# A change to a kernel

A Trainium2 kernel in Tile. Each change is traced through the code before it is run; then its result is given, and at the end why.

## The inputs

From the reference program:

~~~python
D_MODEL = 1024
BATCH = 1
SEQ = 256
DEPTH = 2
CHUNK = 64
N_MIXERS = 2
N_A_LAYERS = (DEPTH + 1) // 2
N_B_LAYERS = DEPTH // 2
N_VRES = max(N_B_LAYERS - 1, 0)
PLE_DIM = 256
D_FF = 2816
RMS_EPS = 1e-6
GMLP_BLOCK = 128
GMLP_WIDTH = 2 * D_MODEL
GMLP_GROUPS = 8
GMLP_GROUP_DIM = GMLP_WIDTH // GMLP_GROUPS
LN_EPS = 1e-5
RWKV_HEAD_DIM = 64
RWKV_HEADS = D_MODEL // RWKV_HEAD_DIM
DECAY_LORA = 64
AAA_LORA = 64
MV_LORA = 32
GATE_LORA = 160
GN_EPS = 64e-5
kernel_name = "hybrid_gmlp_rwkv7_macaron_trunk"
_drawn_inputs = setup_inputs
def setup_inputs(seed: int = 0) -> dict:
    key = jax.random.key(seed)
    ks = iter(jax.random.split(key, 40))
    f32 = jnp.float32
    def nrm(shape, scale):
        return jax.random.normal(next(ks), shape, f32) * scale
    def gain(shape):
        return 1.0 + nrm(shape, 0.05)
    D, E2, E = D_MODEL, 2 * GMLP_WIDTH, GMLP_WIDTH
    NA, NB = N_A_LAYERS, N_B_LAYERS
    return {
        "x": nrm((BATCH, SEQ, D), 1.0),
        "p": nrm((DEPTH, BATCH, SEQ, PLE_DIM), 1.0),
        "norm_g": gain((DEPTH, 8, D)),
        "ffn_w13": nrm((DEPTH, 2, D, 2 * D_FF), D ** -0.5),
        "ffn_w2": nrm((DEPTH, 2, D_FF, D), D_FF ** -0.5),
        "ple_w_gate": nrm((DEPTH, D, D), D ** -0.5),
        "ple_w_proj": nrm((DEPTH, PLE_DIM, D), PLE_DIM ** -0.5),
        "a_w_in": nrm((NA, D, E2), D ** -0.5),
        "a_b_in": nrm((NA, E2), 0.02),
        "a_v_gain": gain((NA, E)),
        "a_w_s": nrm((NA, GMLP_GROUPS, GMLP_BLOCK, GMLP_BLOCK), GMLP_BLOCK ** -0.5),
        "a_b_s": gain((NA, GMLP_GROUPS, GMLP_BLOCK)),
        "a_w_out": nrm((NA, E, D), E ** -0.5),
        "b_mu": jax.random.uniform(next(ks), (NB, 6, D), f32),
        "b_w_in": nrm((NB, 3, D, D), D ** -0.5),
        "b_w0": nrm((NB, D), 0.5),
        "b_w1": nrm((NB, D, DECAY_LORA), D ** -0.5),
        "b_w2": nrm((NB, DECAY_LORA, D), DECAY_LORA ** -0.5),
        "b_a0": nrm((NB, D), 0.1),
        "b_a1": nrm((NB, D, AAA_LORA), D ** -0.5),
        "b_a2": nrm((NB, AAA_LORA, D), AAA_LORA ** -0.5),
        "b_g1": nrm((NB, D, GATE_LORA), D ** -0.5),
        "b_g2": nrm((NB, GATE_LORA, D), GATE_LORA ** -0.5),
        "b_k_k": 0.85 + nrm((NB, D), 0.05),
        "b_k_a": gain((NB, D)),
        "b_r_k": nrm((NB, RWKV_HEADS, RWKV_HEAD_DIM), 0.1),
        "b_lnx": jnp.stack([gain((NB, D)), nrm((NB, D), 0.02)], axis=1),
        "b_w_out": nrm((NB, D, D), D ** -0.5),
        "b_v0": nrm((N_VRES, D), 0.1),
        "b_v1": nrm((N_VRES, D, MV_LORA), D ** -0.5),
        "b_v2": nrm((N_VRES, MV_LORA, D), MV_LORA ** -0.5),
    }
def setup_inputs(seed=0):
    import zlib
    import numpy as np
    out = dict(_drawn_inputs(seed))
    spreads = {}
    factors = {'a_b_in': 2.809, 'b_a0': 2.734, 'b_k_k': 8.0}
    for name, (base, spread) in spreads.items():
        noise = np.random.default_rng([zlib.crc32(name.encode()), seed]).standard_normal(out[name].shape)
        drawn = base * np.exp(spread * noise) if base else spread * noise
        out[name] = __import__('jax').numpy.asarray(drawn.astype(out[name].dtype))
    for name, factor in factors.items():
        out[name] = (out[name] * factor).astype(out[name].dtype)
    return out
~~~

## The kernel

This version passes the check below. Parts that the changes do not touch are left out, as marked.

~~~python
from collections import deque
from contextlib import ExitStack
import numpy as np
import concourse.bass as bass
import concourse.tile as tile
from concourse import mybir
F32 = mybir.dt.float32
F32R = mybir.dt.float32r
AF = mybir.ActivationFunctionType
ALU = mybir.AluOpType
AX = mybir.AxisListType
D = 1024
T = 256
NB = 2
KT = 8
DFF = 2816
FC = 11
H = 16
N = 64
NCH = 4
PLE = 256
DECAY = float(np.exp(-0.5))
CMID = 0.5 * DECAY
def _fit(fn, deg):
    n = deg + 1
    x = 0.5 + 0.5 * np.cos(np.pi * (np.arange(n) + 0.5) / n)
    return [float(c) for c in np.linalg.solve(np.vander(x, n, increasing=True), fn(x))]
CE = _fit(lambda q: np.cosh(CMID * np.sqrt(q)), 3)
CO = _fit(lambda q: np.sinh(CMID * np.sqrt(q)) / np.sqrt(q), 2)
SE, SO = CE[3] ** 0.5, CO[2] ** 0.5
BE, BO = CE[2] / (2 * SE), CO[1] / (2 * SO)
KE, KO = CE[1] - BE * BE, CO[0] - BO * BO
class Trunk:
    NSLOT = 20
    def __init__(self, ctx, tc, io):
# ... lines 36 to 39 left out
        ep = lambda name, bufs=1, **k: ctx.enter_context(tc.tile_pool(name=name, bufs=bufs, **k))
# ... lines 41 to 49 left out
        self.banks = deque(f"P{i}" for i in range(8))
# ... lines 51 to 58 left out
        self.lpool = 0
        self.rn = [None, None]
        self.pq = {}
    def slot(self, name, dt=F32):
        tag = self.free.popleft()
        self.uid += 1
        t = self.slots.tile([128, 2048], dt, name=f"{name}_{self.uid}", tag=tag)
        self.held[id(t)] = (tag, t)
        return t
    def drop(self, *ts):
        for t in ts:
            self.free.append(self.held.pop(id(t))[0])
    def bank(self, name):
        tag = self.banks.popleft()
        self.uid += 1
        t = self.pp.tile([128, 512], F32, name=f"{name}_{self.uid}", tag=tag)
        self.held[id(t)] = (tag, t)
        return t
    def unbank(self, *ts):
        for t in ts:
            self.banks.append(self.held.pop(id(t))[0])
    def small(self, cols, name, bufs=2, dt=F32):
        return self.sp.tile([128, cols], dt, name=name, tag=name, bufs=bufs)
    def emit_dma(self):
        i = self.n_dma
        src, p, n = self.units[i]
        t = self.rawp.tile([128, 1024], F32, name="raw", tag="raw")
        self.nc.sync.dma_start(t[:p, :n], src)
        self.raw[i] = t
        self.n_dma += 1
# ... lines 89 to 97 left out
        eng = self.nc.gpsimd if self.lpool and i % self.lpool == 0 else self.nc.vector
# ... lines 99 to 103 left out
    def pump(self, k, reserve=0, ahead=12):
        while k > 0 and self.n_split < len(self.units) and len(self.free) > reserve \
                and len(self.hl) < ahead:
            self.emit_split()
            k -= 1
    def need(self, i):
        while self.n_split <= i:
            self.emit_split()
        return self.hl[i][1], self.hl[i][2]
    def release(self, i):
        self.drop(self.hl.pop(i)[0])
    def mm3(self, out, lh, ll, rh, rl, start, stop):
        mm = self.nc.tensor.matmul
        mm(out, lhsT=lh, rhs=rh, start=start, stop=False)
        mm(out, lhsT=ll, rhs=rh, start=False, stop=False)
        mm(out, lhsT=lh, rhs=rl, start=False, stop=stop)
    def setup(self):
        nc, io = self.nc, self.io
        c = lambda cols, name, dt=F32: self.cp.tile([128, cols], dt, name=name, tag=name)
# ... lines 123 to 127 left out
        for b in range(NB):
            self.h[b] = hs[:, b * D:(b + 1) * D]
            for q in range(2):
                sl = slice(q * 512, (q + 1) * 512)
                nc.sync.dma_start(self.h[b][:, sl], io["x"][b * 128:(b + 1) * 128, sl])
                if b == 0 and q == 0:
                    nc.sync.dma_start(self.gT, io["gT"])
            if b == 0:
                while self.n_dma < min(4, len(self.units)):
                    self.emit_dma()
        self.mhalf = c(16, "mhalf")
        nc.vector.memset(self.mhalf, -0.5)
        self.ones = c(128, "ones")
        nc.vector.memset(self.ones, 1.0)
        nc.scalar.activation(self.small(1, "pre", 1), self.ones[:, 0:1], AF.Silu)
    def store(self, b, lo, hi):
        self.nc.sync.dma_start(self.io["out"][b * 128:(b + 1) * 128, lo:hi], self.h[b][:, lo:hi])
    def gain_tile(self, row):
        g = self.gp.tile([128, D], F32, name="gbc", tag="gbc")
        self.nc.sync.dma_start(g, row.partition_broadcast(128))
        return g
    def rsqrt_sum(self, name, a, eps, b=None):
        nc = self.nc
        r = self.small(1, name, 4)
        if b is None:
            nc.gpsimd.tensor_scalar(r, a, eps, None, op0=ALU.add)
        else:
            nc.gpsimd.tensor_scalar(r, a, b, eps, op0=ALU.add, op1=ALU.add)
        nc.gpsimd.tensor_tensor(r, r, self.mhalf[:, 0:1], op=ALU.pow)
        return r
    def sq_sum(self, src, scale, acc):
        n = src.shape[-1]
        j = self.sp.tile([128, 512], F32, name="junk", tag="junk", bufs=1)
        self.nc.scalar.activation(j[:, :n], src, AF.Square, scale=scale, accum_out=acc)
    def post_norm(self, b, halves, g, half_step):
        nc = self.nc
        f = 2.0 if half_step else 1.0
        ss = self.small(2, "ss", 4)
        for k in range(2):
            self.sq_sum(halves[k], f / 32.0, ss[:, k:k + 1])
        r = self.rsqrt_sum("rpost", ss[:, 0:1], f * f * 1e-6, ss[:, 1:2])
        for k in range(2):
            sl = slice(k * 512, (k + 1) * 512)
            tmp = self.small(512, "pn", 3)
            nc.vector.scalar_tensor_tensor(tmp, halves[k], r, g[:, sl], op0=ALU.mult, op1=ALU.mult)
            nc.vector.tensor_tensor(self.h[b][:, sl], self.h[b][:, sl], tmp, op=ALU.add)
        self.pre_norm(b)
    def pre_norm(self, b):
        if self.last:
            return
        ss = self.small(2, "ssp", 4)
        for k in range(2):
            self.sq_sum(self.h[b][:, k * 512:(k + 1) * 512], 1.0 / 32.0, ss[:, k:k + 1])
        self.rn[b] = self.rsqrt_sum("rpre", ss[:, 0:1], 1e-6, ss[:, 1:2])
    def transpose_split(self, src, dst, gcol=None, nkt=KT):
        nc = self.nc
        for k0 in range(0, nkt, 4):
            n = min(4, nkt - k0)
            ps = self.bank("tr")
            for k in range(n):
                nc.tensor.transpose(ps[:, k * 128:(k + 1) * 128], src[:, (k0 + k) * 128:(k0 + k + 1) * 128], self.ident)
            if gcol is None:
                v = ps[:, :n * 128].rearrange("p (k t) -> p k t", t=128)
                hi, lo = (d[:, k0:k0 + n, :] for d in dst)
                done = nc.scalar.copy(hi, v), nc.vector.tensor_tensor(lo, v, hi.bitcast(F32), op=ALU.subtract)
            else:
                for k in range(n):
                    v = ps[:, k * 128:(k + 1) * 128]
                    gc = self.gT[:, gcol * 8 + k0 + k:gcol * 8 + k0 + k + 1]
                    hi, lo = (d[:, k0 + k, :] for d in dst)
                    done = (nc.scalar.activation(hi, v, AF.Copy, scale=gc),
                            nc.vector.scalar_tensor_tensor(lo, v, gc, hi.bitcast(F32), op0=ALU.mult, op1=ALU.subtract))
            self.unbank(ps)
        return done
    def xslots(self):
        t = [self.slot("xT", F32R) for _ in range(2)]
        v = [q.rearrange("p (k t) -> p k t", t=T) for q in t]
        return t, [[q[:, :, b * 128:(b + 1) * 128] for q in v] for b in range(NB)]
    def ffn_units(self, f):
# ... lines 207 to 211 left out
        def put(d, c, l):
            d[c] = base + len(u)
            u.extend(l)
        put(at13, 0, w13(0))
        put(at13, 1, w13(1))
        for c in range(2, FC):
            put(at13, c, w13(c))
            put(at2, c - 2, w2(c - 2))
        put(at2, FC - 2, w2(FC - 2))
        put(at2, FC - 1, w2(FC - 1))
        self.units.extend(u)
        return at13, at2
    def ffn(self, l, j, at, filler=None):
# ... lines 225 to 229 left out
        acc = {}
        def start(b):
            if b == 0:
                q, v = self.xslots()
                xs.extend(q)
                xT.extend(v)
            self.transpose_split(self.h[b], xT[b], gcol)
            if self.rn[b] is None:
                self.pre_norm(b)
            rstd[b] = self.rn[b]
# ... lines 240 to 243 left out
        hv = lambda c: ring[c % 4 // 2][:, c % 2]
        xv = [q.rearrange("p (k t) -> p k t", t=T) for q in xs]
        hc_of = {}
        def A(c, b, mid=None):
            ps = self.bank("mm")
            for u in range(4):
                if u == 3 and mid:
                    mid(1)
                wh, wl = self.need(at13[c] + u)
                for q in range(2):
                    k = 2 * u + q
                    sl = slice(q * 512, (q + 1) * 512)
                    self.mm3(ps, xT[b][0][:, k, :], xT[b][1][:, k, :], wh[:, sl], wl[:, sl], k == 0, k == KT - 1)
                if b == 1:
                    self.release(at13[c] + u)
            sg = self.small(256, "k1", 6)
            hc = self.small(256, "k1", 6)
            nc.scalar.activation(sg, ps[:, :256], AF.Silu, scale=rstd[b])
            nc.vector.scalar_tensor_tensor(hc, ps[:, 256:], rstd[b], sg, op0=ALU.mult, op1=ALU.mult)
            self.unbank(ps)
            hc_of[c, b] = hc
        def TR(c, b):
            v = hv(c)[:, :, :, b * 128:(b + 1) * 128]
            self.transpose_split(hc_of.pop((c, b)), (v[:, 0], v[:, 1]), None, 2)
        def rows():
            ps = self.bank("rb")
            for b in range(NB):
                d = self.small(256, "k1", 6)
                nc.vector.tensor_scalar(d[:, :128], self.ident, rstd[b], None, op0=ALU.mult)
                nc.tensor.matmul(ps[:, b * 128:(b + 1) * 128], lhsT=self.ones, rhs=d[:, :128], start=True, stop=True)
            r = self.small(256, "yc", 4)
            nc.scalar.copy(r, ps[:, :T])
            self.unbank(ps)
            return r
        def AT(c):
            ps = [self.bank("mm") for _ in range(2)]
            for u in range(4):
                wh, wl = self.need(at13[c] + u)
                for q in range(2):
                    k = 2 * u + q
                    for j in range(2):
                        for i in range(2):
                            sl = slice(q * 512 + i * 256 + j * 128, q * 512 + i * 256 + j * 128 + 128)
                            self.mm3(ps[j][:, i * T:(i + 1) * T], wh[:, sl], wl[:, sl], xv[0][:, k, :], xv[1][:, k, :],
                                     k == 0 and i == 0, k == KT - 1 and i == 1)
                self.release(at13[c] + u)
                if u % 2:
                    self.pump(1, self.room)
            for j in range(2):
                z = self.small(512, "pn", 3)
                sg = self.small(256, "k1", 6)
                nc.vector.tensor_tensor(z.rearrange("p (i t) -> p i t", i=2), ps[j].rearrange("p (i t) -> p i t", i=2),
                                        rbc.unsqueeze(1).to_broadcast([128, 2, T]), op=ALU.mult)
                self.unbank(ps[j])
                nc.scalar.activation(sg, z[:, :T], AF.Silu)
                nc.vector.tensor_tensor(sg, sg, z[:, T:], op=ALU.mult)
                hi, lo = hv(c)[:, 0, j, :], hv(c)[:, 1, j, :]
                nc.scalar.copy(hi, sg)
                nc.vector.tensor_tensor(lo, sg, hi.bitcast(F32), op=ALU.subtract)
        def Dn(c, b):
            if b not in acc:
                acc[b] = [self.bank("acc") for _ in range(2)]
            v = hv(c)[:, :, :, b * 128:(b + 1) * 128]
            for k in range(2):
                wh, wl = self.need(at2[c] + k)
                for n in range(2):
                    sl = slice(n * 512, (n + 1) * 512)
                    self.mm3(acc[b][n], v[:, 0, k, :], v[:, 1, k, :], wh[:, sl], wl[:, sl],
                             c == 0 and k == 0, c == FC - 1 and k == 1)
                if b == 1:
                    self.release(at2[c] + k)
        P = lambda k: self.pump(k, self.room)
        A(0, 0); P(2); A(1, 0, start); P(1)
        g = self.gain_tile(self.io["norm_g"][l, 1 + 4 * j:2 + 4 * j, :])
        TR(0, 0)
        A(0, 1); P(2); TR(1, 0)
        rbc = rows()
        A(1, 1); P(2); TR(0, 1)
        for c in range(2, FC):
            AT(c); P(1)
            if c == 2:
                TR(1, 1)
            if c < FC - 1:
                Dn(c - 2, 0); P(2)
                Dn(c - 2, 1); P(1)
        self.drop(*xs)
        Dn(FC - 3, 0)
        Dn(FC - 2, 0)
        Dn(FC - 1, 0)
        self.post_norm(0, acc[0], g, True)
        self.unbank(*acc[0])
        P(2)
        Dn(FC - 3, 1)
        P(2)
        Dn(FC - 2, 1)
        P(2)
        nxt(0)
        Dn(FC - 1, 1)
        self.drop(*rs)
        if filler is not None:
            filler()
        self.post_norm(1, acc[1], g, True)
        self.unbank(*acc[1])
        yield
    def ple_units(self, l):
        io = self.io
        base = len(self.units)
        for k in range(2):
            self.units.append((io["wp"][l, k * 128:(k + 1) * 128, :], 128, D))
        at = len(self.units)
        for k in range(KT):
            self.units.append((io["wg"][l, k * 128:(k + 1) * 128, :], 128, D))
        return base, at
    def ple_load(self, l):
        nc = self.nc
        pT = self.slot("pT", F32R)
        pr = self.rawp.tile([128, 1024], F32, name="raw", tag="raw")[:, :512]
        nc.sync.dma_start(pr, self.io["pT"][l])
        nc.scalar.copy(pT[:, :512], pr)
        nc.vector.tensor_tensor(pT[:, 512:1024], pr, pT[:, :512].bitcast(F32), op=ALU.subtract)
        return pT
    def ple_proj(self, l, base):
        nc = self.nc
        pT = self.ple_load(l)
        v = pT[:, :1024].rearrange("p (s k t) -> p s k t", s=2, k=2)
        q = self.slot("pq")
        for b in range(NB):
            for n in range(2):
                sl = slice(n * 512, (n + 1) * 512)
                ps = self.bank("pp")
                for k in range(2):
                    wh, wl = self.need(base + k)
                    ts = slice(b * 128, (b + 1) * 128)
                    self.mm3(ps, v[:, 0, k, ts], v[:, 1, k, ts], wh[:, sl], wl[:, sl], k == 0, k == 1)
                nc.scalar.copy(q[:, b * D + n * 512:b * D + (n + 1) * 512], ps)
                self.unbank(ps)
        for k in range(2):
            self.release(base + k)
        self.drop(pT)
        self.pq[l] = q
    def ple(self, l, base):
        nc = self.nc
        xs, xT, rstd = [], [], [None, None]
        def start(b):
            if b == 0:
                q, v = self.xslots()
                xs.extend(q)
                xT.extend(v)
            rstd[b] = self.rn[b]
            self.transpose_split(self.h[b], xT[b], l * 8 + 6)
# ... lines 394 to 397 left out
        def G(b):
            ps = [self.bank("gate") for _ in range(2)]
            for k in range(KT):
                wh, wl = self.need(base + k)
                for n in range(2):
                    sl = slice(n * 512, (n + 1) * 512)
# ... lines 404 to 414 left out
        def E(b, ps):
            hv = []
            for n in range(2):
                gt = self.small(512, "pn", 3)
                nc.scalar.activation(gt, ps[n], AF.Sigmoid, scale=rstd[b])
                qv = q[:, b * D + n * 512:b * D + (n + 1) * 512]
                nc.vector.tensor_tensor(qv, qv, gt, op=ALU.mult)
                hv.append(qv)
            self.unbank(*ps)
            self.post_norm(b, hv, g, False)
# ... lines 425 to 469 left out
        order = [4, 5, 6, 7, 0, 1]
        at, out = {}, {}
        def put(d, c, l):
            d[c] = len(self.units)
            self.units.extend(l)
# ... lines 475 to 485 left out
    def gmlp(self, plan):
        nc, io = self.nc, self.io
        at, out = plan
        xs, xT, rstd = [], [], [None, None]
        def start(b):
            if b == 0:
                q, v = self.xslots()
                xs.extend(q)
                xT.extend(v)
            rstd[b] = self.rn[b]
            self.transpose_split(self.h[b], xT[b], 2)
# ... lines 497 to 507 left out
        bs = self.sp.tile([128, 8], F32, name="bsT", tag="bsT", bufs=1)
# ... lines 509 to 513 left out
        bias, ut, yT, acc = {}, {}, {}, {}
        vH, vL = [None, None], [None, None]
        def Z(c, b, dst, mid=None):
            if c not in bias:
                bias[c] = self.sp.tile([128, 512], F32, name="bin", tag="pn", bufs=3)
# ... lines 519 to 533 left out
        def V(c, b, mid=None):
            d = vn[b][:, (c - 4) * 512:(c - 3) * 512]
            Z(c, b, d, mid)
            nc.vector.bn_stats(stats[b][:, (c - 4) * 6:(c - 3) * 6], d)
        def LN(b, c):
# ... lines 539 to 545 left out
            if (c, "g") not in bias:
                bias[c, "g"] = self.sp.tile([128, 512], F32, name="vg", tag="pn", bufs=3)
# ... lines 548 to 553 left out
        def U(c, b):
            ut[c, b] = us[b][:, c * 512:(c + 1) * 512]
            Z(c, b, ut[c, b])
        def S(c, b):
            ps = self.bank("s")
            for q in range(2):
                gq = 2 * c + q
                sl = slice(gq * 256, (gq + 1) * 256)
                self.mm3(ps[:, q * 256:(q + 1) * 256], wsv[:, 0, gq, :], wsv[:, 1, gq, :], vH[b][:, sl], vL[b][:, sl], True, True)
            u = ut[c, b]
            for q in range(2):
                sl = slice(q * 256, (q + 1) * 256)
                nc.vector.scalar_tensor_tensor(u[:, sl], ps[:, sl], bs[:, 2 * c + q:2 * c + q + 1], u[:, sl], op0=ALU.add, op1=ALU.mult)
            self.unbank(ps)
        def TR(c, b):
            if c not in yT:
                yT[c] = self.slot("yT", F32R)
            v = yv(c, b)
            self.transpose_split(ut[c, b], (v[:, 0], v[:, 1]), None, 4)
        def yv(c, b):
            return yT[c][:, b * 1024:(b + 1) * 1024].rearrange("p (s k t) -> p s k t", s=2, t=128)
        def Dn(c, b):
            if b not in acc:
                acc[b] = [self.bank("acc") for _ in range(2)]
            v = yv(c, b)
            for k in range(4):
                wh, wl = self.need(out[c] + k)
                for n in range(2):
                    sl = slice(n * 512, (n + 1) * 512)
                    self.mm3(acc[b][n], v[:, 0, k, :], v[:, 1, k, :], wh[:, sl], wl[:, sl],
                             c == 0 and k == 0, c == 3 and k == 3)
                if b == 1:
                    self.release(out[c] + k)
                    self.pump(1)
                    if c == 3 and k == 1:
                        nxt(0)
            if b == 1:
                self.drop(yT.pop(c))
        P = self.pump
        V(4, 0); P(2); V(5, 0, start); P(1)
# ... lines 594 to 596 left out
        V(7, 0); P(2); V(7, 1); P(2)
        LN(0, 0); LN(1, 0)
        us.extend(self.slot("u") for _ in range(NB))
        U(0, 0); P(1); LN(0, 1); U(0, 1); P(1); LN(1, 1)
        U(1, 0); P(1); LN(0, 2); LN(1, 2); U(1, 1); P(1); LN(0, 3); LN(1, 3)
        self.drop(*vn)
        S(0, 0); S(0, 1)
        U(2, 0); P(2); TR(0, 0); U(2, 1); P(2); TR(0, 1)
        S(1, 0); S(1, 1)
        Dn(0, 0); P(2); Dn(0, 1)
        U(3, 0); P(2); TR(1, 0); U(3, 1); P(2); TR(1, 1)
        S(2, 0); S(2, 1)
        self.drop(*xs)
        Dn(1, 0); P(2); Dn(1, 1)
        TR(2, 0)
        S(3, 0); S(3, 1)
        Dn(2, 0)
        TR(3, 0)
        Dn(3, 0)
        TR(2, 1); TR(3, 1)
        self.drop(*vH, *vL, *us, ws)
        self.post_norm(0, acc[0], g, False)
        self.unbank(*acc[0])
        Dn(2, 1); P(2); Dn(3, 1)
        self.post_norm(1, acc[1], g, False)
        self.unbank(*acc[1])
        yield
    def rwkv_units(self):
        io = self.io
        at = {}
        def put(n, l):
            at[n] = len(self.units)
            self.units.extend(l)
        rows = lambda n: [(io["wrkv"][n, k * 128:(k + 1) * 128, :], 128, D) for k in range(KT)]
        put("k", rows(1))
        put("l1", [(io["w1a1"], 128, 1024)])
        put("l2", [(io["w2a2"], 128, 1024)])
        put("r", rows(0))
        put("v", rows(2))
        put("g1", [(io["g1"][q], 128, 640) for q in range(2)])
        put("g2", [(io["g2"][0:128, :], 128, D), (io["g2"][128:160, :], 32, D)])
        put("o", [(io["bwout"][k * 128:(k + 1) * 128, :], 128, D) for k in range(KT)])
        return at
    def rwkv(self, at):
        nc, io = self.nc, self.io
        mm = nc.tensor.matmul
        V, S, G = nc.vector, nc.scalar, nc.gpsimd
        cp, dp = self.rcp, self.rdp
        ct = lambda cols, name, dt=F32: cp.tile([128, cols], dt, name=name, tag=name)
        P = lambda k, res: self.pump(k, res)
        g8 = lambda t: t.rearrange("p (m t) -> p m t", t=T)
        EV, OD = slice(0, 64), slice(64, 128)
        half = (EV, OD)
        X = {}
        mu = lambda n, k: X["chT"][:, n * 8 + k:n * 8 + k + 1]
        vec = lambda n: X["chT"][:, 48 + n * 8:56 + n * 8]
        place = {1: 0, 3: 4, 4: 0, 0: 4, 2: 0, 5: 4}
        def xent(n, i):
            i += place[n]
            return X["xr"][i // 2][:, (i % 2) * 1024:(i % 2 + 1) * 1024].rearrange("p (s k t) -> p s k t", s=2, k=2)
        def xprod(n, pr, lo=0, hi=T, eng=None):
            tv = self.small(512, "pn", 3).rearrange("p (k t) -> p k t", k=2)[:, :, lo:hi]
            x = xent(n, pr)
            hv, dv = g8(X["hnT"]), g8(X["dxT"])
            for q in range(2):
                k = 2 * pr + q
                V.scalar_tensor_tensor(tv[:, q], dv[:, k, lo:hi], mu(n, k), hv[:, k, lo:hi], op0=ALU.mult, op1=ALU.add)
            S.copy(x[:, 0, :, lo:hi], tv)
            xlow()
            pend.append((eng or V, x[:, 1, :, lo:hi], tv, x[:, 0, :, lo:hi]))
        pend = []
        L = {}
        def behind(*names):
            c = ExitStack()
            for n in names:
                c.enter_context(self.tc.issue_after(L[n].ins))
            return c
        def xlow():
            while pend:
                eng, xl, tv, xh = pend.pop()
                i = eng.tensor_tensor(xl, tv, xh.bitcast(F32), op=ALU.subtract)
                if eng is V:
                    L["x"] = i
# ... lines 680 to 710 left out
        self.lpool = 2
        chT, hsel, mk, hnT, dxT, xr = (X[n] for n in ("chT", "hsel", "mk", "hnT", "dxT", "xr"))
        w0h = ct(16, "w0h")
# ... lines 714 to 747 left out
        def knorm(b, ps):
# ... lines 749 to 751 left out
            for q in range(2):
                V.tensor_tensor(kkn[:, q * 512:(q + 1) * 512], ps[q], kkbc[:, q * 512:(q + 1) * 512], op=ALU.mult)
                j = self.sp.tile([128, 512], F32, name="junk", tag="junk", bufs=1)
# ... lines 755 to 760 left out
        def kscale(b):
            k3 = kb[b][:, D:].rearrange("p (h t) -> p h t", t=64)
            G.tensor_tensor(k3, k3, ks[b].unsqueeze(2).to_broadcast([128, 16, 64]), op=ALU.mult)
        def ktr(b):
            for i, dst in enumerate((g8(kT), g8(kk))):
                for q in range(2):
                    ps = self.bank("tr")
                    for k in range(4):
                        o = i * D + (4 * q + k) * 128
                        nc.tensor.transpose(ps[:, k * 128:(k + 1) * 128], kb[b][:, o:o + 128], self.ident)
                    (S.copy if i or not b else V.tensor_copy)(dst[:, 4 * q:4 * q + 4, b * 128:(b + 1) * 128], ps.rearrange("p (k t) -> p k t", t=128))
                    self.unbank(ps)
            self.drop(kb[b])
# ... lines 774 to 779 left out
        kT, kk = self.slot("kT"), self.slot("kk")
# ... lines 781 to 783 left out
        wh, wl = self.need(at["l1"])
# ... lines 785 to 803 left out
        tw, av = self.slot("tw"), self.slot("a")
        wh, wl = self.need(at["l2"])
# ... lines 806 to 810 left out
        def low(j, g):
# ... lines 812 to 816 left out
            for q in range(2):
                m = 2 * g + q
                if j == 0:
                    S.activation(g8(tw)[:, m], ps[:, q * T:(q + 1) * T], AF.Tanh, bias=w0h[:, m:m + 1], scale=0.5)
                else:
                    S.activation(g8(av)[:, m], ps[:, q * T:(q + 1) * T], AF.Sigmoid, bias=vec(1)[:, m:m + 1])
            self.unbank(ps)
        q2, eo = self.slot("q2"), self.slot("eo")
        def scan(d, o):
            V.tensor_copy(hd(zt), hd(d))
            V.memset(hd(d), 0.0)
            V.tensor_tensor_scan(o, d, zt, 0.0, op0=ALU.mult, op1=ALU.add)
        def poly(i):
            sl = slice(i * 1024, (i + 1) * 1024)
            t, q, e, o = tw[:, sl], q2[:, sl], eo[:, :1024], eo[:, 1024:]
            return [
                lambda: S.activation(q, t, AF.Square),
                lambda: S.activation(e, q, AF.Square, scale=SE, bias=cb[:, 0:1]),
                lambda: S.activation(o, q, AF.Square, scale=SO, bias=cb[:, 1:2]),
                lambda: V.scalar_tensor_tensor(e, e, KE, q, op0=ALU.add, op1=ALU.mult),
                lambda: L.update(p=V.scalar_tensor_tensor(o, o, KO, t, op0=ALU.add, op1=ALU.mult)),
                lambda: V.scalar_tensor_tensor(q, e, CE[0], o, op0=ALU.add, op1=ALU.subtract),
                lambda: V.scalar_tensor_tensor(e, e, CE[0], o, op0=ALU.add, op1=ALU.add),
                lambda: scan(q, t),
                lambda: V.tensor_scalar(gC3[:, i * 16:(i + 1) * 16], c3(t)[:, :, N - 1:N], cm ** N, None, op0=ALU.mult),
                lambda: scan(e, q),
            ]
        def ab(i):
            sl = slice(i * 1024, (i + 1) * 1024)
            V.tensor_tensor(bt[:, sl], bt[:, sl], q2[:, sl], op=ALU.mult)
            ki, gi = c3(kk[:, sl]), c3(tw[:, sl])
            V.scalar_tensor_tensor(ki[:, :, 1:N], ki[:, :, 1:N], -1.0 / cm, gi[:, :, 0:N - 1], op0=ALU.mult, op1=ALU.mult)
            V.tensor_scalar(ki[:, :, 0:1], ki[:, :, 0:1], -1.0 / cm, None, op0=ALU.mult)
        steps = deque()
        def step(n):
            while n and steps:
                steps.popleft()()
                n -= 1
        for i in range(2):
            steps.extend(poly(i))
            steps.append(lambda i=i: ab(i))
        self.lpool = 0
        for g in range(4):
            low(0, g)
            xprod(0, g)
            if g == 0:
                knorm(1, p1)
            if g == 1:
                step(1)
        xlow()
        kscale(0)
        step(2)
        P(1, 2)
        ktr(0)
        for g in range(4):
            low(1, g)
            P(1, 2)
        step(4)
        kscale(1)
        ktr(1)
        self.release(at["l2"])
        bt = self.slot("bt")
        for i in range(4):
            sl = slice(i * 512, (i + 1) * 512)
            G.tensor_tensor(bt[:, sl], kk[:, sl], av[:, sl], op=ALU.mult)
        psr = [self.bank("r") for _ in range(4)]
        for k in range(KT):
            x = xent(0, k // 2)
            wh, wl = self.need(at["r"] + k)
            if k == 4:
                xr[:2] = [self.slot("xr", F32R) for _ in range(2)]
            for m in range(KT):
                ms = slice(m * 128, (m + 1) * 128)
                self.mm3(psr[m // 2][:, (m % 2) * T:(m % 2 + 1) * T], wh[:, ms], wl[:, ms], x[:, 0, k % 2, :], x[:, 1, k % 2, :],
                         k == 0 and m % 2 == 0, k == KT - 1 and m % 2 == 1)
            self.release(at["r"] + k)
            if k == 2:
                self.lpool = 2
            step(2)
            if k > 3:
                xprod(2, k - 4, eng=G)
            P(1, 3)
        xlow()
        step(99)
        self.drop(eo)
        gam, kt, ta = tw, q2, kk
        for m in range(KT):
            S.activation(g8(av)[:, m], g8(av)[:, m], AF.Identity, scale=vec(3)[:, m:m + 1], bias=w0h[:, 8 + m:9 + m])
        G.tensor_tensor(kT, kT, av, op=ALU.mult)
        self.drop(av)
        mx = self.slot("mx")
        blk = lambda t: t.rearrange("p (a b) -> p a b", b=32)
        md, mo = mx[:, :1024], mx[:, 1024:]
        for j in range(2):
            pd, po = self.bank("m"), self.bank("m")
            for i in range(16):
                p, c = 4 * j + i // 4, i % 4
                for h in range(2):
                    lo, hi = slice(0, 32), slice(32, 64)
                    b_, a_ = c4(bt)[half[h], p, c], c4(ta)[half[h], p, c]
                    for out, k, rs, cs in ((pd, 0, lo, lo), (pd, 32, hi, hi), (po, 0, lo, hi)):
                        o = h * 64 + k
                        mm(out[o:o + 32, i * 32:(i + 1) * 32], lhsT=b_[:, rs], rhs=a_[:, cs], start=True, stop=True)
            S.copy(md[:, j * 512:(j + 1) * 512], pd)
            for o in (0, 64):
                S.copy(mo[o:o + 32, j * 512:(j + 1) * 512], po[o:o + 32])
            self.unbank(pd, po)
        Wu, Mu, pr_ = blk(zt), blk(wu_[:, 1024:]), blk(md)
        V.memset(hd(zt), 0.0)
        V.memset(zt[:, 0:1024:33], 1.0)
        V.transpose(Mu, blk(md).rearrange("p n t -> p t n"))
        def sub(t0, t1):
            for t in range(t0, t1):
                V.tensor_tensor(pr_[:, :t, :t], Mu[:, t, 0:t].unsqueeze(1).to_broadcast([128, t, t]),
                                Wu[:, 0:t, 0:t].rearrange("p s i -> p i s"), op=ALU.mult)
                L["sub"] = V.tensor_reduce(Wu[:, t, 0:t], pr_[:, :t, :t], axis=AX.X, op=ALU.add)
        V.tensor_tensor(kt, kt, kT, op=ALU.mult)
        for q in range(4):
            xprod(5, q, eng=G)
        xlow()
        self.drop(hnT, dxT)
        gs = lambda t, g: t[:, g * 512:(g + 1) * 512].rearrange("p (m c t) -> p m c t", m=2, c=4)
        sk = [self.slot("sk") for _ in range(4)]
        skv = [t.rearrange("p (m h c t) -> p m h c t", m=2, h=2, c=4) for t in sk]
        for g in range(4):
            pv = psr[g].rearrange("p (m c t) -> p m c t", m=2, c=4)
            for h in range(2):
                S.copy(skv[g][half[h], :, h, :, 0:64], gs(ta, g)[half[h]])
                V.tensor_tensor(skv[g][half[h], :, h, :, 64:128], pv[half[h]], gs(gam, g)[half[h]], op=ALU.mult)
            V.tensor_tensor(kT[:, g * 512:(g + 1) * 512], kT[:, g * 512:(g + 1) * 512], psr[g], op=ALU.mult)
        self.unbank(*psr)
        self.drop(gam, ta)
        self.lpool = 1
        psv = [[self.bank("v") for _ in range(2)] for _ in range(NB)]
        rb_ = self.slot("rb")
        rbv = c4(rb_)
        late = []
        for k in range(KT):
            x = xent(2, k // 2)
            wh, wl = self.need(at["v"] + k)
            for b in range(NB):
                ts = slice(b * 128, (b + 1) * 128)
                for q in range(2):
                    sl = slice(q * 512, (q + 1) * 512)
                    self.mm3(psv[b][q], x[:, 0, k % 2, ts], x[:, 1, k % 2, ts], wh[:, sl], wl[:, sl], k == 0, k == KT - 1)
            self.release(at["v"] + k)
            sub(*((1, 9), (9, 12), (12, 15), (15, 17), (17, 19), (19, 21), (21, 23), (23, 24))[k])
            P(1, 2)
            g, m = k // 2, k % 2
            psb = self.bank("rb") if m == 0 else psb
            for h in range(2):
                hh, ho = half[h], half[1 - h]
                ps = self.bank("sc")
                pv = ps.rearrange("p (c t) -> p c t", c=4)
                for c in range(NCH):
                    mm(pv[ho, c], lhsT=c4(kt)[hh, k, c], rhs=skv[g][hh, m, h, c, :], start=True, stop=True)
                S.copy(skv[g][ho, m, h], pv[ho])
                a = skv[g][ho, m, h], skv[g][ho, m, h], mk[ho].unsqueeze(1).to_broadcast([64, 4, 128])
                if k > 5:
                    late.append(a)
                else:
                    G.tensor_tensor(*a, op=ALU.mult)
                self.unbank(ps)
            for c in range(NCH):
                for h in range(2):
                    hh = half[h]
                    mm(psb.rearrange("p (m c t) -> p m c t", m=2, c=4)[hh, m, c], lhsT=c4(bt)[hh, k, c], rhs=skv[g][hh, m, h, c, 64:128], start=True, stop=True)
            if m:
                S.copy(rb_[:, g * 512:(g + 1) * 512], psb)
# ... lines 986 to 988 left out
        sub(24, 32)
        self.drop(*xr[:2])
        vn = self.slot("vn")
        for b in range(NB):
# ... lines 993 to 998 left out
        for c in range(NCH):
            rs = half[c % 2]
            S.activation(svv[c // 2][OD, c % 2, :, 0, :], vv[rs, c // 2, :, 0, :], AF.Copy, scale=ck[rs, 0:1])
            S.activation(svv[c // 2][EV, c % 2, :, 1, :], vv[rs, c // 2, :, 1, :], AF.Copy, scale=ck[rs, 0:1])
        G.memset(svv[0][EV, 0, :, 0, :], 0.0)
        G.memset(svv[0][OD, 0, :, 1, :], 0.0)
# ... lines 1005 to 1066 left out
        def gains(b):
            gn = X["gn"]
            if b == 0:
                G8["la"] = self.gain_tile(io["lnx"][0:1, :])
            bs = slice(b * D, (b + 1) * D)
            G.tensor_tensor(vn[:, bs], vn[:, bs], gn[:, bs], op=ALU.mult)
            G.tensor_tensor(gn[:, bs], gn[:, bs], G8["la"], op=ALU.mult)
# ... lines 1074 to 1122 left out
        self.lpool = 0
# ... lines 1124 to 1128 left out
        gpost = self.gain_tile(io["norm_g"][1, 3:4, :])
# ... lines 1130 to 1211 left out
        def spread(c):
            v = norm[c, "v"] = self.small(8, "gv", 2)
            for q in range(2):
                j = self.small(256, "k1", 6)
                with behind("u"):
                    S.activation(j, norm[c, q], AF.Square, scale=0.125)
                V.tensor_reduce(v[:, 4 * q:4 * q + 4], r4(j), axis=AX.X, op=ALU.add)
            G.tensor_scalar(v, v, ck[:, 1:2], None, op0=ALU.add)
            G.tensor_tensor(v, v, self.mhalf[:, 0:8], op=ALU.pow)
        def scaled(c):
            v = norm.pop((c, "v"))
            with behind("c"):
                for q in range(2):
                    ms = slice(4 * q, 4 * q + 4)
                    yc = norm.pop((c, q))
                    vb = v[:, 4 * q:4 * q + 4].unsqueeze(2).to_broadcast([128, 4, 64])
                    for h in range(2):
                        L["z"] = V.tensor_tensor(yv[half[c % 2], c // 2, ms, h, :], r4(yc)[half[h]], vb[half[h]], op=ALU.mult)
        def tail(b):
            e = V if b else G
            for q in range(2):
                sl = slice(b * D + q * 512, b * D + (q + 1) * 512)
                e.tensor_tensor(yo[:, sl], yo[:, sl], X["gn"][:, sl], op=ALU.mult)
                L["g"] = e.tensor_tensor(yo[:, sl], yo[:, sl], vn[:, sl], op=ALU.add)
                if b:
                    otr(b, q)
        def otr(b, q):
            if q == 0:
                oT[b] = self.slot("oT", F32R)
            dst = oT[b].rearrange("p (s k t) -> p s k t", s=2, t=128)
            sl = slice(b * D + q * 512, b * D + (q + 1) * 512)
            L["ts"], L["tv"] = self.transpose_split(yo[:, sl], (dst[:, 0, 4 * q:4 * q + 4], dst[:, 1, 4 * q:4 * q + 4]), None, 4)
        def Dn(b):
            ps = [self.bank("o") for _ in range(2)]
            v = oT[b].rearrange("p (s k t) -> p s k t", s=2, t=128)
            for k in range(KT):
                wh, wl = self.need(at["o"] + k)
                for q in range(2):
                    sl = slice(q * 512, (q + 1) * 512)
                    self.mm3(ps[q], v[:, 0, k, :], v[:, 1, k, :], wh[:, sl], wl[:, sl], k == 0, k == KT - 1)
                if b:
                    self.release(at["o"] + k)
                    P(1, 0)
                    if k == 4:
                        nxt(0)
            return ps
        chunk(0)
        with behind("n"):
            P(1, 2)
        gate2(1)
        gains(1)
        chunk(1)
        with behind("n"):
            P(1, 2)
        chunk(2)
        self.drop(*bn)
        tail(0)
        with behind("n"):
            P(2, 2)
        chunk(3)
        spread(3)
        scaled(3)
        self.drop(*sk, *sv, xx, rb_)
        a0 = Dn(0)
        tail(1)
        with behind("ts", "tv"):
            P(2, 2)
            self.post_norm(0, a0, gpost, False)
        self.unbank(*a0)
        a1 = Dn(1)
        self.drop(*oT, yo, vn, X["gn"])
        self.post_norm(1, a1, gpost, False)
        self.unbank(*a1)
        yield
    def run(self, stages):
        names = [q[0] for q in stages]
        plan, gens = [], []
        for i, st in enumerate(stages):
            if st[0] == "ffn":
                plan.append(self.ffn_units(st[1] * 2 + st[2]))
            elif st[0] == "ple":
                plan.append(self.ple_units(st[1]))
            elif st[0] == "gmlp":
                plan.append(self.gmlp_units())
            else:
                plan.append(self.rwkv_units())
        for i, st in enumerate(stages):
            if st[0] == "ffn":
                fill = None
                if i + 1 < len(stages) and names[i + 1] == "ple":
                    fill = lambda l=st[1], a=plan[i + 1][0]: self.ple_proj(l, a)
                gens.append(self.ffn(st[1], st[2], plan[i], fill))
            elif st[0] == "ple":
                gens.append(self.ple(st[1], plan[i][1]))
            elif st[0] == "gmlp":
                gens.append(self.gmlp(plan[i]))
            else:
                gens.append(self.rwkv(plan[i]))
        self.setup()
        starts = [next(q) for q in gens] + [lambda b: None]
        for q in gens:
            next(q)
        if names[0] != "ffn":
            for b in range(NB):
                self.pre_norm(b)
        if names[0] == "ple":
            self.ple_proj(stages[0][1], plan[0][0])
        starts[0](0)
        for i, q in enumerate(gens):
            self.last = i + 1 == len(gens)
            self.room = 7 if not self.last and names[i + 1] == "rwkv" else 2
            q.send(starts[i + 1])
        for b in self.left:
            self.store(b, 0, D)
STAGES = [("ffn", 0, 0), ("gmlp",), ("ffn", 0, 1), ("ple", 0),
          ("ffn", 1, 0), ("rwkv",), ("ffn", 1, 1), ("ple", 1)]
def layout(inp):
# ... lines 1329 to 1335 left out
    a["gT"] = g.reshape(16, KT, 128).transpose(2, 0, 1).reshape(128, 128)
    w = f("ffn_w13").reshape(4, 4, 2, 128, 2, FC, 256)
    a["w13"] = w.transpose(0, 5, 1, 3, 2, 4, 6).reshape(4, FC, 4, 128, 1024)
    a["w2"] = f("ffn_w2").reshape(4, 2 * FC, 128, D)
    a["wp"] = f("ple_w_proj")
    a["wg"] = f("ple_w_gate")
# ... lines 1342 to 1355 left out
    a["mk"] = np.tile(np.concatenate([lt, le], 1), (2, 1))
    up = np.exp(CMID * np.arange(1, N + 1))
    a["ck"] = np.tile(np.stack([up, 64e-5 * up * up], 1), (2, 1)).astype(np.float32)
# ... lines 1359 to 1366 left out
def build(arrays, stages=None):
    stages = stages or STAGES
    import concourse.bacc as bacc
    nc = bacc.Bacc("TRN2", target_bir_lowering=False, num_devices=1)
    io = {k: nc.dram_tensor(f"in_{k}", v.shape, F32, kind="ExternalInput").ap() for k, v in arrays.items()}
    io["out"] = nc.dram_tensor("out_0_dram", (T, D), F32, kind="ExternalOutput").ap()
    with tile.TileContext(nc) as tc:
        with ExitStack() as ctx:
            Trunk(ctx, tc, io).run(stages)
    return nc
def kernel(**inputs):
    from concourse.bass_utils import run_bass_kernel_spmd as run
    arrays = layout(inputs)
    nc = build(arrays)
    r = run(nc, [{f"in_{k}": v for k, v in arrays.items()}], core_ids=[0])
    return r.results[0]["out_0_dram"].reshape(1, T, D)
~~~

## The check

Each version is built for the chip and then run in the instruction-level simulator with its race detector on. The run must end, and the outputs must be finite and agree with the reference within bounds. A version can fail by a data race, a semaphore race, a deadlock, NaN or inf, wrong values, a read of memory that it has not written, or a refusal by the build. The simulator fills memory that was never written with NaN and refuses most reads of bytes that still belong to an earlier tile. Tile gives a tile its slot at its first write; tiles of one tag take their slots in the order in which the code first writes them, while other ready work may be reordered; a deadlock over slots is found when the kernel is built. The race detector takes semaphore waits and drains, with what follows from them, as order. Queue order serves between TensorE's matmuls and transposes, except in the row-tile case below; on another engine it does not order a compute instruction's write after an earlier compute instruction's read, whatever the distance. It also counts as data races, when nothing orders them, two engines on one PSUM bank and 32-partition quadrant, reads included; two matmuls from different row tiles of one tiling mode into one bank and quadrant; and two Pool instructions in which different Q7 cores both read or both write the same 16 partitions, the cores being counted from each operand's start partition. A wait on an engine's compute instruction covers its earlier compute instructions. Most reads of SBUF or PSUM bytes last written under another tensor's name are refused, padding included.

## Change 1, to the kernel above

~~~diff
--- before.py
+++ after.py
@@ -159,18 +159,20 @@
         n = src.shape[-1]
         j = self.sp.tile([128, 512], F32, name="junk", tag="junk", bufs=1)
         self.nc.scalar.activation(j[:, :n], src, AF.Square, scale=scale, accum_out=acc)
-    def post_norm(self, b, halves, g, half_step):
+    def post_norm(self, b, halves, g, half_step, banks=()):
         nc = self.nc
         f = 2.0 if half_step else 1.0
         ss = self.small(2, "ss", 4)
+        mg = []
         for k in range(2):
             self.sq_sum(halves[k], f / 32.0, ss[:, k:k + 1])
+            mg.append(self.small(512, "pn", 3))
+            nc.vector.tensor_tensor(mg[k], halves[k], g[:, k * 512:(k + 1) * 512], op=ALU.mult)
+        self.unbank(*banks)
         r = self.rsqrt_sum("rpost", ss[:, 0:1], f * f * 1e-6, ss[:, 1:2])
         for k in range(2):
-            sl = slice(k * 512, (k + 1) * 512)
-            tmp = self.small(512, "pn", 3)
-            nc.vector.scalar_tensor_tensor(tmp, halves[k], r, g[:, sl], op0=ALU.mult, op1=ALU.mult)
-            nc.vector.tensor_tensor(self.h[b][:, sl], self.h[b][:, sl], tmp, op=ALU.add)
+            hv = self.h[b][:, k * 512:(k + 1) * 512]
+            nc.vector.scalar_tensor_tensor(hv, mg[k], r, hv, op0=ALU.mult, op1=ALU.add)
         self.pre_norm(b)
     def pre_norm(self, b):
         if self.last:
@@ -304,13 +306,16 @@
             if b not in acc:
                 acc[b] = [self.bank("acc") for _ in range(2)]
             v = hv(c)[:, :, :, b * 128:(b + 1) * 128]
-            for k in range(2):
+            order = [(k, n) for k in range(2) for n in range(2)]
+            if c == FC - 1:
+                order.sort(key=lambda q: q[1])
+            for k, n in order:
                 wh, wl = self.need(at2[c] + k)
-                for n in range(2):
-                    sl = slice(n * 512, (n + 1) * 512)
-                    self.mm3(acc[b][n], v[:, 0, k, :], v[:, 1, k, :], wh[:, sl], wl[:, sl],
-                             c == 0 and k == 0, c == FC - 1 and k == 1)
-                if b == 1:
+                sl = slice(n * 512, (n + 1) * 512)
+                self.mm3(acc[b][n], v[:, 0, k, :], v[:, 1, k, :], wh[:, sl], wl[:, sl],
+                         c == 0 and k == 0, c == FC - 1 and k == 1)
+            if b == 1:
+                for k in range(2):
                     self.release(at2[c] + k)
         P = lambda k: self.pump(k, self.room)
         A(0, 0); P(2); A(1, 0, start); P(1)
@@ -330,8 +335,7 @@
         Dn(FC - 3, 0)
         Dn(FC - 2, 0)
         Dn(FC - 1, 0)
-        self.post_norm(0, acc[0], g, True)
-        self.unbank(*acc[0])
+        self.post_norm(0, acc[0], g, True, acc[0])
         P(2)
         Dn(FC - 3, 1)
         P(2)
@@ -342,8 +346,7 @@
         self.drop(*rs)
         if filler is not None:
             filler()
-        self.post_norm(1, acc[1], g, True)
-        self.unbank(*acc[1])
+        self.post_norm(1, acc[1], g, True, acc[1])
         yield
     def ple_units(self, l):
         io = self.io
@@ -615,11 +618,9 @@
         Dn(3, 0)
         TR(2, 1); TR(3, 1)
         self.drop(*vH, *vL, *us, ws)
-        self.post_norm(0, acc[0], g, False)
-        self.unbank(*acc[0])
+        self.post_norm(0, acc[0], g, False, acc[0])
         Dn(2, 1); P(2); Dn(3, 1)
-        self.post_norm(1, acc[1], g, False)
-        self.unbank(*acc[1])
+        self.post_norm(1, acc[1], g, False, acc[1])
         yield
     def rwkv_units(self):
         io = self.io
@@ -873,41 +874,13 @@
             P(1, 2)
         step(4)
         kscale(1)
-        ktr(1)
         self.release(at["l2"])
         bt = self.slot("bt")
-        for i in range(4):
-            sl = slice(i * 512, (i + 1) * 512)
-            G.tensor_tensor(bt[:, sl], kk[:, sl], av[:, sl], op=ALU.mult)
-        psr = [self.bank("r") for _ in range(4)]
-        for k in range(KT):
-            x = xent(0, k // 2)
-            wh, wl = self.need(at["r"] + k)
-            if k == 4:
-                xr[:2] = [self.slot("xr", F32R) for _ in range(2)]
-            for m in range(KT):
-                ms = slice(m * 128, (m + 1) * 128)
-                self.mm3(psr[m // 2][:, (m % 2) * T:(m % 2 + 1) * T], wh[:, ms], wl[:, ms], x[:, 0, k % 2, :], x[:, 1, k % 2, :],
-                         k == 0 and m % 2 == 0, k == KT - 1 and m % 2 == 1)
-            self.release(at["r"] + k)
-            if k == 2:
-                self.lpool = 2
-            step(2)
-            if k > 3:
-                xprod(2, k - 4, eng=G)
-            P(1, 3)
-        xlow()
-        step(99)
-        self.drop(eo)
         gam, kt, ta = tw, q2, kk
-        for m in range(KT):
-            S.activation(g8(av)[:, m], g8(av)[:, m], AF.Identity, scale=vec(3)[:, m:m + 1], bias=w0h[:, 8 + m:9 + m])
-        G.tensor_tensor(kT, kT, av, op=ALU.mult)
-        self.drop(av)
         mx = self.slot("mx")
         blk = lambda t: t.rearrange("p (a b) -> p a b", b=32)
         md, mo = mx[:, :1024], mx[:, 1024:]
-        for j in range(2):
+        def triangle(j):
             pd, po = self.bank("m"), self.bank("m")
             for i in range(16):
                 p, c = 4 * j + i // 4, i % 4
@@ -921,6 +894,37 @@
             for o in (0, 64):
                 S.copy(mo[o:o + 32, j * 512:(j + 1) * 512], po[o:o + 32])
             self.unbank(pd, po)
+        psr = [self.bank("r") for _ in range(4)]
+        for k in range(KT):
+            x = xent(0, k // 2)
+            wh, wl = self.need(at["r"] + k)
+            if k == 4:
+                xr[:2] = [self.slot("xr", F32R) for _ in range(2)]
+            for m in range(KT):
+                ms = slice(m * 128, (m + 1) * 128)
+                self.mm3(psr[m // 2][:, (m % 2) * T:(m % 2 + 1) * T], wh[:, ms], wl[:, ms], x[:, 0, k % 2, :], x[:, 1, k % 2, :],
+                         k == 0 and m % 2 == 0, k == KT - 1 and m % 2 == 1)
+            self.release(at["r"] + k)
+            step(2)
+            if k == 1:
+                self.lpool = 1
+                ktr(1)
+                for i in range(4):
+                    sl = slice(i * 512, (i + 1) * 512)
+                    G.tensor_tensor(bt[:, sl], kk[:, sl], av[:, sl], op=ALU.mult)
+            if k == 6:
+                triangle(0)
+            if k > 3:
+                xprod(2, k - 4, eng=G)
+            P(1, 6 if k > 4 else 3)
+        xlow()
+        step(99)
+        self.drop(eo)
+        triangle(1)
+        for m in range(KT):
+            S.activation(g8(av)[:, m], g8(av)[:, m], AF.Identity, scale=vec(3)[:, m:m + 1], bias=w0h[:, 8 + m:9 + m])
+        G.tensor_tensor(kT, kT, av, op=ALU.mult)
+        self.drop(av)
         Wu, Mu, pr_ = blk(zt), blk(wu_[:, 1024:]), blk(md)
         V.memset(hd(zt), 0.0)
         V.memset(zt[:, 0:1024:33], 1.0)
@@ -931,10 +935,6 @@
                                 Wu[:, 0:t, 0:t].rearrange("p s i -> p i s"), op=ALU.mult)
                 L["sub"] = V.tensor_reduce(Wu[:, t, 0:t], pr_[:, :t, :t], axis=AX.X, op=ALU.add)
         V.tensor_tensor(kt, kt, kT, op=ALU.mult)
-        for q in range(4):
-            xprod(5, q, eng=G)
-        xlow()
-        self.drop(hnT, dxT)
         gs = lambda t, g: t[:, g * 512:(g + 1) * 512].rearrange("p (m c t) -> p m c t", m=2, c=4)
         sk = [self.slot("sk") for _ in range(4)]
         skv = [t.rearrange("p (m h c t) -> p m h c t", m=2, h=2, c=4) for t in sk]
@@ -946,7 +946,10 @@
             V.tensor_tensor(kT[:, g * 512:(g + 1) * 512], kT[:, g * 512:(g + 1) * 512], psr[g], op=ALU.mult)
         self.unbank(*psr)
         self.drop(gam, ta)
-        self.lpool = 1
+        for q in range(4):
+            xprod(5, q, eng=G)
+        xlow()
+        self.drop(hnT, dxT)
         psv = [[self.bank("v") for _ in range(2)] for _ in range(NB)]
         rb_ = self.slot("rb")
         rbv = c4(rb_)
@@ -1276,12 +1279,10 @@
         tail(1)
         with behind("ts", "tv"):
             P(2, 2)
-            self.post_norm(0, a0, gpost, False)
-        self.unbank(*a0)
+            self.post_norm(0, a0, gpost, False, a0)
         a1 = Dn(1)
         self.drop(*oT, yo, vn, X["gn"])
-        self.post_norm(1, a1, gpost, False)
-        self.unbank(*a1)
+        self.post_norm(1, a1, gpost, False, a1)
         yield
     def run(self, stages):
         names = [q[0] for q in stages]
~~~

### Trace

1. The diff, hunk by hunk.
 - `post_norm`: new argument `banks`. Two `mg` tiles of tag `pn` (bufs=3) receive `halves[k]*g`, the banks are given back early, and one `scalar_tensor_tensor` per half updates `self.h[b]`.
 - ffn `Dn`: for c = FC-1 the (k, n) pairs are sorted by n, and releases follow the loop.
 - ffn, gmlp and rwkv callers: `unbank` moves inside `post_norm`.
 - rwkv before the r loop: `ktr(1)` and the four `bt` products leave, `mx` is taken earlier, and the `m` matmuls become `triangle(j)`.
 - rwkv r loop: at k == 1, `lpool`, `ktr(1)` and the `bt` products; at k == 6, `triangle(0)`; reserve 6 for k > 4. `triangle(1)`, the `av` activations and the `kT` product follow the loop.
 - `xprod(5, ...)`, `xlow()` and `drop(hnT, dxT)` move behind the `sk` block; the later `self.lpool = 1` goes.

2. `post_norm` arithmetic. Before, tmp = halves·r·g was added to h. Now `scalar_tensor_tensor(hv, mg[k], r, hv, op0=ALU.mult, op1=ALU.add)` gives mg·r + h, the same value up to rounding. `r` is a [128,1] scalar, and in-place use of `hv` is element for element. The multiply has one PSUM input (`halves[k]`) and one SBUF input, within the Trainium skill's PSUM limit of one PSUM tensor for VectorE.

3. Do two live `pn` tiles fit in three buffers? `mg[0]` and `mg[1]` are live together, and the printed `pn` users around the calls (`gt`, `z`, `tv` among them) are consumed before. Two of three fits. `self.unbank(*banks)` runs after both `sq_sum` calls and both multiplies are issued, so the bank's last readers precede any new tile on that tag. ScalarE and VectorE both read one bank, but the read pair is one that Tile orders by bank. This closes.

4. ffn `Dn` at c = FC-1: the order is (0,0), (1,0), (0,1), (1,1). Start is `c == 0 and k == 0`, false here. Stop falls on k = 1 for each n, the last group of that bank. `need(at2[c] + 0)` is called again for n = 1, and `hl` still holds it because `release` comes after the loop. For b = 1 both units were split by `Dn(c, 0)`, so no extra slot is drawn. It closes.

5. Slots around the r loop. The pumps before it use reserve 2, so if they are at their floor free is 2, then 3 after releasing `l2`, then 1 after `bt` and `mx`. Releases give 2 at k = 0; `kb[1]` returns at k = 1, giving 4, then a pump leaves 3. At k = 4 the two `xr` slots bring it to 1, and the release to 2. Trips 5, 6 and 7 do not pump with reserve 6 and end near 4 or 5, then `eo` and `av` add two, so four `sk` slots fit. Earlier allocation is partly left out, so the starting floor is not fully provable, but the arithmetic shows no shortage.

6. Now the order between the deferred steps and the moved block. `steps` is filled by `steps.extend(poly(i))` and then `steps.append(lambda i=i: ab(i))`. The list in `poly` has ten lambdas: three `S.activation`, two products, two sums, `scan(q, t)`, the `gC3` scaling, `scan(e, q)`. So entry 11 is `ab(0)` and entry 22 is `ab(1)`.

7. Steps consumed before the loop: `step(1)` at g == 1, `step(2)` after `kscale(0)`, `step(4)` after the second `low` loop. That is 7. The body of `low` is partly left out; if it called `step` as well, entry 11 would only come sooner.

8. The loop by hand.
 - k = 0: `self.release(at["r"] + k)`, then `step(2)` runs entries 8 and 9. `k == 1` is false.
 - k = 1: `step(2)` runs entries 10 and 11. Entry 11 is `ab(0)`. Only after that comes `if k == 1:` with `ktr(1)` and the `G.tensor_tensor(bt[:, sl], kk[:, sl], av[:, sl], op=ALU.mult)` loop.

9. What does `ab(0)` read then? Its first line is `V.tensor_tensor(bt[:, sl], bt[:, sl], q2[:, sl], op=ALU.mult)` with sl = 0:1024. `bt` was made by `bt = self.slot("bt")` just before, and in code order nothing writes it between that line and this one: the four products that did so formerly stood ahead of the loop and now stand behind this `step(2)`. Is there another writer? `triangle` only reads `bt` through `c4(bt)`, and `psr`, `xprod` and `low` do not name it. So the first instruction on `bt` reads 1024 columns of it before any write under that name. Tile derives dependencies from code order, so it cannot move the later products ahead of this read.

10. `ab(0)` goes on to scale `ki = c3(kk[:, sl])` in place. `ktr(0)` wrote only columns `0:128` of each 256-wide block of `kk` (b = 0); the b = 1 half comes from `ktr(1)`, not yet issued. So `kk` also is read half unwritten. Afterwards `ktr(1)` would overwrite that half unscaled, and the `bt` products would replace `bt` without the `q2` factor, using scaled b = 0 entries. Wrong values would therefore follow even if the read were allowed.

11. Whose bytes are they? `bt` sits in a slot of the 20 shared `slots` tags, which earlier stages reuse many times. The read meets bytes last written under another tensor's name, or never written: either is refused.

12. The remaining places. `triangle(0)` at k = 6 follows `ab(0)` and takes two banks beside four `r` banks and the one returned by `ktr`, within eight. `triangle(1)` follows `step(99)`, hence `ab(1)`. `ta` is `kk`, defined before use. `xprod(5, ...)` after the `sk` block still precedes `drop(hnT, dxT)`, and `hnT` and `dxT` are not released earlier. `kt, kT` products keep their order. No second fault is found.

13. Weighing: the read of `bt` in trip k = 1 is fixed by the deque count, 7 + 2 + 2 = 11, on every schedule, and it is met before the consequent wrong values. The forecast is a refused read of memory that was not written by that tile.

Verdict before the run: it reads memory that it has not written, or goes out of bounds (chance of passing: 3 in 100).

### Result

The version read memory that it had not written, or went out of bounds.

~~~text
RuntimeError: Attempt to read data for sbuf tensor kk_476_7477 (id: 900) accessed memory that's potentially conflicting with
  - w_448_7107 (line 65, 
~~~

## Trying a fix

Step 10 found it: `kk_476_7477` is the `kk` of entry 11, `ab(0)`, with its b = 1 columns still holding `w_448_7107`; line 65 belongs to that older tile, and the message is cut there. `ktr(1)` and the `bt` products must precede `step(2)` in trip 1.

~~~diff
--- before.py
+++ after.py
@@ -906,5 +906,4 @@
                          k == 0 and m % 2 == 0, k == KT - 1 and m % 2 == 1)
             self.release(at["r"] + k)
-            step(2)
             if k == 1:
                 self.lpool = 1
@@ -913,4 +912,5 @@
                     sl = slice(i * 512, (i + 1) * 512)
                     G.tensor_tensor(bt[:, sl], kk[:, sl], av[:, sl], op=ALU.mult)
+            step(2)
             if k == 6:
                 triangle(0)
~~~

Trip 0 ends at entry 9, so both halves of `kk` and all of `bt` are written before entries 10 and 11. Entry 21 is past by `triangle(0)`, which reads only what `ab(0)` made, and `triangle(1)` follows `ab(1)`. No slot or bank call changes its order, so the counts that already built stay. What remains is a fault hidden behind the first, in the early bank returns or the moved `xprod(5, ...)`, or a slot deadlock from the new order; neither looks likely. Chance of passing: 85 in 100.

The patched version passed the check.

The run confirms that placing `ktr(1)` and the `bt` products before trip 1's `step(2)` suffices; the patched version was not run on a chip. This cures the fault and keeps every part of the change. It gives up only the place of entries 10 and 11 ahead of that block in code order. The forecast's "Trip 0 ends at entry 9" rests on no call of `step` in the left-out lines of `low` and `knorm`. No other printed place needs the same mend.

## Why change 1 failed

A tile's bytes count as its own only once they are written under its name; the check refuses most reads of bytes last written under another tensor's name. Before the change, `ktr(1)` and the four products stood ahead of the whole r loop, so no entry that the loop drained could come before them.

The instruction refused is likely one of the two `ki` lines: neither needs the `q2` result of `scan(e, q)`, nor `bt`'s slot, so either may be scheduled ahead of the `bt` line.

A chip would be harmed: by the code, `ktr(1)` would later overwrite the scaled half and the products would replace `bt` without the `q2` factor (not run).

The trace in hindsight. Steps 8 to 10 decided it: the deque count puts `ab(0)` ahead of `ktr(1)` and the `bt` products.

Step 13 is right that the deque count puts the read of `bt` before its products, but false in forecasting that read as the refused one: the tile reported is `kk`, which step 10 had named only as a further read. Both come from the same misplacement, and code order alone does not fix which is refused first.

The recount holds: 10 + 1 = 11 entries per half, 7 + 2 + 2 = 11 at k = 1. Step 7 rests on the left-out parts of `low` and `knorm`, and step 5 on an unproven slot floor. Step 2's "one PSUM input (`halves[k]`)" is false of the call in `E` of `ple`, which passes SBUF slices of `q`; that call reads no PSUM tensor, so the limit is kept there too.

The pass settles for the checker the doubts over `triangle(0)`, the `post_norm` rewrite and the slot count: the patched version leaves the first two unchanged and takes and gives back slots in the same code order as the failing one. It has neither early read.

To carry over. When writers are moved into a loop that also drains a queue of deferred steps, count the queue entries trip by trip and check that every tile an entry reads, each half of it, is written in code order before that entry runs.
